# A change to a kernel

A Trainium2 kernel in raw Bass. Each change is traced through the code before it is run; then its result is given, and at the end why.

## The inputs

From the reference program:

~~~python
D_MODEL = 2048
BATCH = 1
SEQ = 256
DEPTH = 1
CHUNK = 64
N_MIXERS = 2
N_RWKV = (DEPTH + N_MIXERS - 1) // N_MIXERS
N_MAMBA = DEPTH // N_MIXERS
RWKV_HEAD = 64
RWKV_HEADS = D_MODEL // RWKV_HEAD
LORA_DECAY = 96
LORA_ICLR = 96
LORA_VALUE = 64
LORA_GATE = 256
GN_EPS = 64e-5
SSM_INNER = 2 * D_MODEL
SSM_HEAD = 64
SSM_HEADS = SSM_INNER // SSM_HEAD
SSM_GROUPS = 8
SSM_HPG = SSM_HEADS // SSM_GROUPS
SSM_STATE = 128
SSM_CONV = 4
SSM_BC = SSM_GROUPS * SSM_STATE
SSM_CONV_DIM = SSM_INNER + 2 * SSM_BC
SSM_PROJ = SSM_INNER + SSM_CONV_DIM + SSM_HEADS
FFN_HIDDEN = 5504
FFN_CONV = 3
RMS_EPS = 1e-6
N_MOD = 6
ATTN_WIDTH = D_MODEL // 2
HEAD_DIM = 64
N_Q_HEADS = ATTN_WIDTH // HEAD_DIM
N_KV_HEADS = 2
GROUP = N_Q_HEADS // N_KV_HEADS
KV_WIDTH = N_KV_HEADS * HEAD_DIM
WINDOW = 128
BLOCK = 128
RNN_WIDTH = D_MODEL - ATTN_WIDTH
RNN_HEAD_DIM = 128
N_RNN_HEADS = RNN_WIDTH // RNN_HEAD_DIM
MIX_WIDTH = ATTN_WIDTH + RNN_WIDTH
D_FF = 4 * D_MODEL
EPS = 1e-6
def setup_inputs(seed=0):
    out = dict(first_inputs(seed))
    for name, value in second_inputs(seed + 1).items():
        if name != "x":
            out[name + "_2"] = value
    return out
def setup_inputs(seed=0):
    import zlib
    import numpy as np
    out = dict(_drawn_inputs(seed))
    spreads = {}
    factors = {'rwkv_w1': 3.418,
     'rwkv_w2': 3.391,
     'rwkv_a0': 2.79,
     'rwkv_ln_b': 8.0,
     'ffn_conv_b': 8.0,
     'rnn_lb_logits_2': 8.0,
     'rnn_norm_gain_2': 2.827,
     'attn_sinks_2': 2.728,
     'attn_out_gain_2': 3.177}
    for name, (base, spread) in spreads.items():
        noise = np.random.default_rng([zlib.crc32(name.encode()), seed]).standard_normal(out[name].shape)
        drawn = base * np.exp(spread * noise) if base else spread * noise
        out[name] = jnp.asarray(drawn.astype(out[name].dtype))
    for name, factor in factors.items():
        out[name] = (out[name] * factor).astype(out[name].dtype)
    return out
~~~

## The kernel

This version passes the check below. Parts that the changes do not touch are left out, as marked.

~~~python
from contextlib import ExitStack
import numpy as np
import concourse.bass as bass
from concourse import mybir
ALU = mybir.AluOpType
ACT = mybir.ActivationFunctionType
AX = mybir.AxisListType.X
F32 = mybir.dt.float32
FR = mybir.dt.float32r
U32 = mybir.dt.uint32
P = 128
T = 256
# ... lines 13 to 40 left out
    at, out = 0, {}
# ... lines 42 to 48 left out
    def up(self, name, by=1):
        self[name] = self.get(name, 0) + by
        return self[name]
class Steps:
    def __init__(self, sem, names):
        self.sem, self.n = sem, len(names)
        self.place = {name: i + 1 for i, name in enumerate(names)}
    def __call__(self, b, name):
        return self.sem, b * self.n + self.place[name]
# ... lines 58 to 63 left out
class Gemm:
    def __init__(self, groups, tile0):
        self.groups, self.tile0 = groups, tile0
        self.first, self.end = groups[0][0]["number"], groups[-1][-1]["number"] + 1
# ... lines 68 to 72 left out
def two_blocks(nc, A):
    ctx = ExitStack()
    with ctx:
        def sem(name):
            return ctx.enter_context(nc.semaphore("s_" + name))
        def sb(stack, name, shape, dt=F32):
            return stack.enter_context(nc.sbuf_tensor(name, shape, dt))
# ... lines 80 to 90 left out
        def plan_gemm(W, segments, k_tiles):
            groups = []
            for segs in segments:
                width = sum(n for _, n in segs) * P
                chunks = []
                for k in range(0, len(k_tiles), 4):
                    ks = k_tiles[k:k + 4]
                    parts, at = [], 0
                    for first, n in segs:
                        src = W[ks[0] * P:(ks[-1] + 1) * P, first * P:(first + n) * P].rearrange(
# ... lines 101 to 116 left out
        g_o = plan_gemm(wo_, quads, list(range(ND)))
# ... lines 118 to 154 left out
        end_s = len(stream)
        for n, c in enumerate(flat(g_o)):
# ... lines 157 to 171 left out
        for gm in [g_r, g_k, g_v, g_o] + [x for p in g_f for x in p] + [g_p, g_o2] + [x for p in g_m for x in p]:
            if gm in (g_r, g_o, g_f[0][0], g_p, g_o2):
# ... lines 174 to 178 left out
                tile_bank.append(b)
                tile_before.append(in_bank.get(b))
                in_bank[b] = i
        s_first, s_x0, s_l1 = sem("first"), sem("x0"), sem("l1")
        s_raw = [sem(f"raw{i}") for i in range(RAWN)]
        s_wh, s_wl, s_used, s_tile = sem("wh"), sem("wl"), sem("used"), sem("tile")
        s_evh, s_acc, s_ev = sem("evh"), sem("acc"), sem("ev")
        s_adp, s_row, s_rowc = sem("adp"), sem("row"), sem("rowc")
        s_ada, s_adamm, s_mod = sem("ada"), sem("adamm"), sem("mod")
        s_bar = sem("bar")
        s_sc, s_bt, s_ga, s_gb = sem("sc"), sem("bt"), sem("ga"), sem("gb")
        s_sq, s_sp, s_sqmm, s_rt, s_rst = sem("sq"), sem("sp"), sem("sqmm"), sem("rt"), sem("rst")
        s_nm, s_h, s_pad, s_sh, s_mix, s_lora, s_lo = (
            sem("nm"), sem("h"), sem("pad"), sem("sh"), sem("mix"), sem("lora"), sem("lo"))
        s_xh, s_xl = sem("xh"), sem("xl")
        s_rs, s_xn, s_pm, s_pg, s_um = sem("rs"), sem("xn"), sem("pm"), sem("pg"), sem("um")
        s_utz, s_ut, s_cv, s_cv1, s_cv2, s_sl, s_gv = (
            sem("utz"), sem("ut"), sem("cv"), sem("cv1"), sem("cv2"), sem("sl"), sem("gv"))
        s_fh, s_fl = sem("fh"), sem("fl")
        s_y0, s_y1, s_y2 = sem("y0"), sem("y1"), sem("y2")
        s_m64, s_lw0, s_lw1, s_z0 = sem("m64"), sem("lw0"), sem("lw1"), sem("z0")
        s_di, s_kdd, s_kz, s_kd, s_vtp, s_vt, s_mk = (
            sem("di"), sem("kdd"), sem("kz"), sem("kd"), sem("vtp"), sem("vt"), sem("mk"))
# ... lines 202 to 208 stand in the diff
        zA = Steps(sem("zA"), "sq lg rs ln".split())
        zV = Steps(sem("zV"), "mean nrm add out".split())
        tP = Steps(sem("tP"), [f"{x}{lv}" for lv in range(6) for x in "wtq" if x != "t" or 0 < lv < 5])
        tV = Steps(sem("tV"), [f"{x}{lv}" for lv in range(6) for x in "wtq" if x != "t" or lv < 5])
        sP = Steps(sem("sP"), "u0 t0 s0 y0 u1 t1 s1 y1 u2 t2 s2 y2 u3 t3 y3".split())
        sA = Steps(sem("sA"), "r0 r1 r2 r3 y1".split())
        sV = Steps(sem("sV"), "u0 stt0 sd0 st0 u1 stt1 sd1 st1 u2 stt2 sd2 u3".split())
        halves_of = [f"L{n}_{i}" for n in range(8) for i in range(2)]
        gP = Steps(sem("gP"), "d0 d1 L0_0 L0_1 it0 it1".split() + halves_of[2:]
                   + "o0 o1 n0 o2 n1 o3 n2 n3 b0 b1 b2 b3".split())
        gA = Steps(sem("gA"), "lb f q g cq1 ck1 it0 it1".split()
                   + [f"{x}{n}" for n in range(2, 7) for x in ("cq", "ck")] + "L5_0 L5_1 cq7 ck7".split()
                   + "L6_0 L6_1 L7_0 L7_1 sq0 sq1 sq2 sq3 rt".split())
        gV = Steps(sem("gV"), "lb0 lb2 lb3 lbr lb4 lb5 ff ky fq e1 d0 d1 q1 k1".split()
                   + [x for n in range(MASKED) for x in (f"L{n}_0", f"L{n}_1", f"e{n + 2}", f"q{n + 2}", f"k{n + 2}")]
                   + "q7 k7 og0 og1 og2 og3 rs rc fin0 fin1 fin2 fin3".split())
        hP = Steps(sem("hP"), "sc tr av".split())
        hA = Steps(sem("hA"), "ex pr pt".split())
        hV = Steps(sem("hV"), "ss mx nm dn rc".split())
        def ada_half_no(number, k):
            return number + 1 if number < EARLY else EARLY + 2 * (number - EARLY) + k + 1
        def ada_done(number):
            return ada_half_no(number, 1)
        chunk_done, n_used = {}, 0
        for gm in [g_r, g_k, g_v, g_o] + [x for p in g_f for x in p] + [g_p, g_o2] + [x for p in g_m for x in p]:
# ... lines 234 to 241 left out
        V = sb(ctx, "V", [P, NVEC])
# ... lines 243 to 256 left out
        pair_yu = ctx.enter_context(nc.psum_tensor("ps45", [P, 2, 512], F32))
        banks += [pair_yu[:, 0, :], pair_yu[:, 1, :]]
        banks += [ctx.enter_context(nc.psum_tensor(f"ps{i}", [P, 512], F32)) for i in range(6, 8)]
        RAW, ACC, WH, WL = {}, {}, {}, {}
        def raw_ring(stack, tag):
            RAW[tag] = sb(stack, f"RAW{tag}", [P, DEPTH[tag], 2048])
            if tag in "asb":
                ACC[tag] = sb(stack, f"ACC{tag}", [P, 1 if tag == "b" else 2, 1024])
        def weight_rings(stack, tag):
            WH[tag] = sb(stack, f"WH{tag}", [P, WN, 2048], FR)
            WL[tag] = sb(stack, f"WL{tag}", [P, WN, 2048], FR)
        st_a = ExitStack()
        HV = sb(st_a, "HV", [P, ND, T + 1])
        TH = sb(st_a, "TH", [96, T])
        AL = sb(st_a, "AL", [96, T])
        SG = sb(st_a, "SG", [P, 2, T])
        K = sb(st_a, "K", [P, ND, T])
        W2 = sb(st_a, "W2", [96, 256])
        A2 = sb(st_a, "A2", [96, 256])
        st_raw = ExitStack()
        raw_ring(st_raw, "a")
        st_r = ExitStack()
        XA = sb(st_r, "XA", [P, ND, 2 * T], FR)
        weight_rings(st_r, "a")
# ... lines 281 to 287 stand in the diff
        TS = sb(st_s, "TS", [P, 8, 64])
        WS = sb(st_s, "WS", [P, 8, 64])
        QSS = [sb(st_s, f"QS{q}", [P, 8, 64]) for q in range(2)]
        ST = sb(st_s, "ST", [P, 2, 64])
        STT = XX[:, 3, 0:P].rearrange("p (i n) -> p i n", i=2)
        SD = sb(st_s, "SD", [P, 2, 128])
# ... lines 294 to 299 stand in the diff
        RS = RST[:, :].rearrange("p (m n) -> p m n", m=4)
        Y1s = [MX[:, 2 * q:2 * q + 2, :].rearrange("p i t -> p (i t)") for q in range(2)]
        Y2 = XX[:, 0:2, :].rearrange("p i t -> p (i t)")
        st_f = ExitStack()
        FA = sb(st_f, "FA", [P, 15, 2 * T], FR)
        UT = sb(st_f, "UT", [P, 4, T + 2])
        CVR = sb(st_f, "CVR", [P, 4, T])
        st_f.close()
        st_c = ExitStack()
        PJ = sb(st_c, "PJ", [P, NP_, T])
        st_b = ExitStack()
        raw_ring(st_b, "b")
        XB = sb(st_b, "XB", [P, ND, 2 * T], FR)
        weight_rings(st_b, "b")
        st_b.close()
        st_e = ExitStack()
        KY = sb(st_e, "KY", [P, 8, T])
        FQ = sb(st_e, "FQ", [P, 8, T])
        AM = sb(st_e, "AM", [P, 16, P])
        IT = sb(st_e, "IT", [P, 16, P])
        AU = sb(st_e, "AU", [P, 8, P])
        HN = sb(st_e, "HN", [P, 16])
        st_e.close()
# ... lines 323 to 452 left out
        ROUND = [("a", "z"), ("a", "a"), ("e", "m1"), ("a", "n"), ("e", "v"), ("p", "w"), ("a", "bt0"),
                 ("a", "bt1"), ("a", "g0"), ("a", "g1"), ("a", "g2"), ("a", "g3"), ("e", "g"), ("a", "bb"),
                 ("a", "bv")]
        READER = {"z": (aA, "s1"), "a": (aA, "a1"), "n": (aV, "max"), "bt0": (aA, "bkt0"),
                  "bt1": (aA, "bkt1"), "g0": (aV, "gm0"), "g1": (aV, "gm1"), "g2": (aV, "gm2"), "g3": (aV, "gm3"),
                  "bb": (aV, "bo"), "bv": (aA, "uv1"), "m1": (zV, "mean"), "v": (zA, "lg"),
# ... lines 459 to 474 left out
        def a_bank(b, name):
            return side_bank["a", b, name]
# ... lines 477 to 519 left out
        def g8(x):
            return x.rearrange("p (m n) -> p m n", m=8)
        AT_STATS = {(1, 0): (0, 1, 2), (1, 1): (3, 4, 5), (2, 0): (6, 7)}
        first_banks = [tile_bank[g_o2.tile0 + t] for t in range(4)]
        o_banks = [banks[b][:, :] for b in range(7) if b not in first_banks]
        b_banks = o_banks + [banks[7][:, :]]
        f_uses = []
        for (a, a_end), (f1, f2) in zip(thirds, g_f):
            for g, chunks in enumerate(f1.groups):
                i0 = a + 2 * g
                f_uses.append((i0, min(2, a_end - i0)))
        ring_of = [("a", 0, end_r, None), ("s", end_r, end_s, (s_bar, 4)), ("b", end_s, end_p, (s_bar, 8)),
                   ("d", end_p, end_m, (s_tile, g_p.tile_end))]
        def tag_of(i):
            return next(tag for tag, lo, hi, _ in ring_of if lo <= i < hi)
        def acc_of(tag, piece):
            return ACC[tag][:, 0 if tag == "b" else piece % 2, :]
        slot_of, landed, seen = [], [], [0] * RAWN
        for tag, lo, hi, _ in ring_of:
            for i in range(lo, hi):
                slot = (i - lo) % DEPTH[tag]
                slot_of.append(slot)
                seen[slot] += 16 * len(stream[i]["parts"])
# ... lines 543 to 551 stand in the diff
                            sp.wait_ge(s_ada, ada_done(old["number"]))
                            if old["number"] < EARLY:
                                sp.wait_ge(s_adp, old["number"] + 1)
                        else:
                            sp.wait_ge(s_wl, old["number"] + 1)
                    for dst, src in stream[i]["parts"]:
                        sp.dma_start(dst(RAW[tag], slot_of[i]), src).then_inc(s_raw[slot_of[i]], 16)
            for q in range(4):
                sp.wait_ge(s_xn, 3 * ND + 4 * q + 4)
                sp.dma_start(A["out"][:, 4 * q:4 * q + 4, :], X[:, 4 * q:4 * q + 4, :]).then_inc(s_out, 16)
            sp.wait_ge(s_out, 64)
        def tensor_program(pe):
            tally = Tally()
            at = [0]
            last7 = [None]
            def take7():
                if last7[0] is not None:
                    pe.wait_ge(*last7[0])
            def early_half(i):
                item = stream[i]
                piece, kc = item["piece"], item["kc"]
                if kc == 0 and piece == 1:
                    take7()
# ... lines 575 to 582 left out
            def early_rows(piece):
                pe.wait_ge(s_ada, ada_done(8 * piece + 7))
# ... lines 585 to 589 left out
            def early_column(piece):
# ... lines 591 to 596 left out
                mm.then_inc(s_adamm, 1)
# ... lines 598 to 608 left out
            def walk_to(end):
                while at[0] < end:
# ... lines 611 to 614 left out
                    elif item["kind"] == "ada" and item["kc"] == 7:
                        piece = item["piece"]
                        pe.wait_ge(s_ada, ada_done(item["number"]))
# ... lines 618 to 621 left out
                        mm.then_inc(s_adamm, 1)
                        last7[0] = (s_mod, piece + 1)
            def walk(number):
                walk_to(place[number] + 1)
# ... lines 626 to 637 left out
            def rms(stage, n, first=0):
                for j in range(first, n):
# ... lines 640 to 693 left out
            def side(r):
                b = r + 1 if r < 7 else None
                e = r - 2 if r > 1 else None
                if b is not None:
# ... lines 698 to 704 left out
                    mm.then_inc(aP.sem, 1)
# ... lines 706 to 709 left out
                    mm.then_inc(aP.sem, 1)
# ... lines 711 to 714 left out
                if b is not None:
                    pe.wait_ge(*aA(b, "sq"))
                    pe.matmul(take("a", b, "n")[:, :], blk, kp[:, :], start=True, stop=True).then_inc(aP.sem, 1)
                yield
                if e is not None:
                    pe.wait_ge(*zA(e, "sq"))
                    pe.matmul(take("e", e, "v")[:, :], blk, Y2, start=True, stop=True).then_inc(zP.sem, 1)
                yield
                if r in (2, 4, 6, 8):
                    piece = 5 + r // 2
                    bank = take("p", r, "w")
                    pe.wait_ge(s_ada, ada_done(8 * piece + 7))
# ... lines 727 to 729 left out
                    mm.then_inc(s_adamm, 1)
                yield
                yield
                if b is not None:
                    pe.wait_ge(*aV(b, "bk"))
                    for gg in range(2):
# ... lines 736 to 738 left out
                        mm.then_inc(aP.sem, 1)
                    yield
                    pe.wait_ge(*aV(b, "ar0"))
                    for gg in range(2):
                        bank = [take("a", b, f"g{2 * gg + h}") for h in range(2)]
                        for m in range(4):
                            for h in range(2):
# ... lines 746 to 748 left out
                                if m == 3:
                                    mm.then_inc(aP.sem, 1)
                        yield
                if e is not None:
                    pe.wait_ge(s_lw1, 16 * e + 16)
                    bank = take("e", e, "g")
                    for i in range(2):
                        for k in range(2):
                            mm = pe.matmul(bank[:, i * T:(i + 1) * T], G2[:, k, i * P:(i + 1) * P], SG[:, k, :],
                                           start=(k == 0), stop=(k == 1))
                    mm.then_inc(zP.sem, 1)
                if b is not None:
                    pe.wait_ge(*aV(b, "bo1"))
                    pe.matmul(take("a", b, "bb")[:, :], blk, BO[:, :], start=True, stop=True).then_inc(aP.sem, 1)
                    bank = take("a", b, "bv")
# ... lines 764 to 766 left out
                    mm.then_inc(aP.sem, 1)
                yield
            def stage_t(b):
                GM, QS = sets[b % 3]["GM"], QSS[b % 2]
                pe.wait_ge(*aV(b, "gm3"))
                if b:
                    pe.wait_ge(*tV(b - 1, "q5"))
                for lv in range(6):
                    if lv:
                        pe.wait_ge(*tV(b, f"t{lv - 1}"))
# ... lines 777 to 782 left out
                    pe.wait_ge(*tV(b, f"w{lv}"))
                    if lv:
                        pe.wait_ge(*tV(b, f"q{lv - 1}"))
# ... lines 786 to 797 left out
            def stage_s(b):
# ... lines 799 to 801 left out
                pe.wait_ge(*aA(b, "uv1"))
                pe.wait_ge(*aG(b, "zu"))
                pe.wait_ge(*aV(b, "gm3"))
                for c in range(4):
# ... lines 806 to 819 left out
                    mm.then_inc(sP.sem, 1)
                    yield
                    pe.wait_ge(*sA(b, f"r{c}"))
                    if c == 0:
                        pe.wait_ge(*tV(b, "q5"))
# ... lines 825 to 829 left out
                    mm.then_inc(sP.sem, 1)
                    yield
                    pe.wait_ge(*sV(b, f"u{c}"))
                    if c < 3:
                        pe.wait_ge(*aA(b, "bkt1"))
# ... lines 835 to 839 left out
                        mm.then_inc(sP.sem, 1)
# ... lines 841 to 849 left out
                    mm.then_inc(sP.sem, 1)
                    yield
            def heads():
                for n in range(66):
# ... lines 854 to 871 left out
                    if n % 4 == 1 and h:
# ... lines 873 to 878 left out
                        bo = banks[7]
                        pe.matmul(bo[o, 0:P], VT[:, 0, d], PT[:, sl, 0:P], start=True, stop=True)
                        pe.matmul(bo[o, P:2 * P], VT[:, 0, d], PT[:, sl, P:2 * P], start=True, stop=False)
                        pe.matmul(bo[o, P:2 * P], VT[:, 1, d], PT[:, sl, 2 * P:3 * P], start=False,
# ... lines 883 to 913 left out
            def hgrn():
# ... lines 915 to 953 left out
                for step in range(5):
# ... lines 955 to 965 left out
                    if step:
                        pe.wait_ge(*gA(0, f"sq{step - 1}"))
# ... lines 968 to 1029 left out
            at[0] = end_s
            barrier(pe, tally)
            lim = g_p.end
            gemm(g_o, xb, lambda k: (s_xl, split_at["o"] + k + 1), lim, hook=stat_behind("o"))
# ... lines 1034 to 1048 left out
            for f1, f2 in g_m:
                first, final = f1 is g_m[0][0], f2 is g_m[-1][1]
                gemm(f1, xd, lambda k: (s_xl, split_at["m"] + k + 1), lim, stage="m" if first else None)
# ... lines 1052 to 1055 left out
        def scalar_program(act):
            tally = Tally()
            at = [0]
            def walk(number):
                while at[0] <= place[number]:
                    i = at[0]
                    item = stream[i]
                    at[0] += 1
                    if item["kind"] == "w":
                        n, size, tag = item["number"], item["size"], tag_of(i)
                        act.wait_ge(*landed[i])
                        if n >= WN:
                            act.wait_ge(*chunk_done[n - WN])
                        act.activation(WH[tag][:, n % WN, 0:size], RAW[tag][:, slot_of[i], 0:size],
                                       ACT.Copy).then_inc(s_wh, 1)
# ... lines 1071 to 1075 left out
            def root(stage):
                act.wait_ge(s_sqmm, sum_end[stage])
                act.activation(rst(stage), banks[7][:, 0:T], ACT.Sqrt, scale=1.0 / (P * n_sq[stage]),
# ... lines 1079 to 1084 left out
            def squared(stage, gm, j, n_pg):
# ... lines 1086 to 1088 left out
                act.activation(R[:, j, :], R[:, j, :], ACT.Copy, scale=GB[:, j:j + 1]).then_inc(s_rs, 1)
# ... lines 1090 to 1097 left out
            def residual(stage, gm, first):
                for j in range(first, ND):
                    square_of(stage, gm, j)
                root(stage)
                for j in range(12, ND):
                    act.activation(R[:, j, :], R[:, j, :], ACT.Copy, scale=GB[:, j:j + 1]).then_inc(s_rs, 1)
            def raw_norm(stage, behind, dst, gain, first):
                for j in range(ND):
                    if j in (5, 9):
                        walk(first + j // 4 + 1)
                    act.wait_ge(s_xn, xn_at[behind] + j // 2 * 2 + 2)
                    act.activation(dst(j)[:, 0:T], X[:, j, :], ACT.Copy, scale=vec(gain, j, 1)).then_inc(s_xh, 1)
                    square(stage, j, X[:, j, :])
            def gemm(gm, limit, evac, hook=None, evac_first=()):
                for g, chunks in enumerate(gm.groups):
                    for ci, ch in enumerate(chunks):
                        walk(min(ch["number"] + 2, limit - 1))
# ... lines 1115 to 1149 left out
            def prenorm(stage, dst, scale, bias, first):
                for j in range(ND):
                    if j in (8, 12):
                        walk(first + j // 4)
                    i = (mx_at[stage] + j) % 4
                    act.wait_ge(s_nm, nm_at[stage] + j + 1)
                    act.activation(MX[:, i, :], MX[:, i, :], ACT.Identity, scale=scale(j),
# ... lines 1157 to 1159 left out
            def side(r):
                b = r + 1 if r < 7 else None
                e = r - 2 if r > 1 else None
                if b is not None:
                    s, j0 = sets[b % 3], 2 * b
                    BKT, UV = s["BKT"], s["UV"]
                    if b:
                        act.wait_ge(*aV(b - 1, "bo1"))
                    for i in range(2):
                        a = act.activation(b2(kk)[:, i, :], K[:, j0 + i, :], ACT.Copy, scale=vec("rwkv_k_k", j0 + i, 1))
                    a.then_inc(aA.sem, 1)
                    act.wait_ge(*aA(b, "kk"))
                    act.activation(kp[:, :], kk[:, :], ACT.Square).then_inc(aA.sem, 1)
                    act.wait_ge(*aP(b, "z"))
                    for i in range(2):
                        a = act.activation(b2(sig)[:, i, :], a_bank(b, "z")[:, i * T:(i + 1) * T], ACT.Sigmoid,
                                           bias=vec("rwkv_w0", j0 + i, 1))
                    a.then_inc(aA.sem, 1)
                    act.wait_ge(*aP(b, "a"))
                    for i in range(2):
                        a = act.activation(b2(a_)[:, i, :], a_bank(b, "a")[:, i * T:(i + 1) * T], ACT.Sigmoid,
                                           bias=vec("rwkv_a0", j0 + i, 1))
                    a.then_inc(aA.sem, 1)
                yield
                if e is not None:
# ... lines 1185 to 1207 stand in the diff
                    act.activation(Y2, e_bank(e, "v")[:, :], ACT.Ln, scale=1.0 / 64, bias=cst("eps_head")).then_inc(
                        zA.sem, 1)
                    act.wait_ge(*zA(e, "lg"))
                    act.activation(Y2, Y2, ACT.Exp, scale=-0.5).then_inc(zA.sem, 1)
                yield
                yield
                if e is not None:
                    y, k0 = Y1s[e % 2], 2 * e
                    act.wait_ge(*zV(e, "nrm"))
                    for i in range(2):
                        yi = y[:, i * T:(i + 1) * T]
                        a = act.activation(yi, yi, ACT.Identity, scale=vec("rwkv_ln_w", k0 + i, 1),
                                           bias=vec("rwkv_ln_b", k0 + i, 1))
                    a.then_inc(zA.sem, 1)
                yield
                if b is not None:
                    if b > 2:
                        act.wait_ge(*sP(b - 3, "y3"))
                    for gg in range(2):
                        act.wait_ge(*aP(b, f"bt{gg}"))
                        act.activation(BKT[:, 4 * gg:4 * gg + 4, :], b4(a_bank(b, f"bt{gg}")),
                                       ACT.Copy).then_inc(aA.sem, 1)
                    yield
                    yield
                    yield
                    bvv = b4(a_bank(b, "bv"))
                    act.wait_ge(*aP(b, "bv"))
                    act.activation(UV[0:64, :, 0, :], bvv[0:64], ACT.Copy)
                    act.activation(UV[64:128, :, 1, :], bvv[64:128], ACT.Copy).then_inc(aA.sem, 1)
                yield
            def stage_s(b):
                for c in range(4):
# ... lines 1240 to 1242 left out
                    act.wait_ge(*sP(b, f"u{c}"))
# ... lines 1244 to 1247 left out
                act.wait_ge(*sP(b, "y3"))
# ... lines 1249 to 1252 left out
            def heads():
                for n in range(66):
                    h = n // 4
                    sl = h % 2
                    if n % 4 == 0 and h < 16:
                        sm = SM[:, h, :]
                        act.wait_ge(*hV(h, "nm"))
                        act.activation(SS[:, sl, 0:128], SS[:, sl, 0:128], ACT.Exp, bias=sm[:, 0:1],
                                       accum_out=sm[:, 2:3])
                        act.activation(SS[:, sl, 128:384], SS[:, sl, 128:384], ACT.Exp, bias=sm[:, 1:2],
                                       accum_out=sm[:, 3:4])
                        act.activation(sm[:, 4:6], sm[:, 0:2], ACT.Exp,
                                       bias=vec("attn_sinks_2", h, 1)).then_inc(hA.sem, 1)
                    if n % 4 == 1:
                        if h < 16:
                            sm = SM[:, h, :]
                            act.wait_ge(*hV(h, "rc"))
                            act.activation(SS[:, sl, 0:128], SS[:, sl, 0:128], ACT.Copy, scale=sm[:, 6:7])
                            act.activation(SS[:, sl, 128:384], SS[:, sl, 128:384], ACT.Copy,
                                           scale=sm[:, 7:8]).then_inc(hA.sem, 1)
# ... lines 1273 to 1281 left out
            def gained(j):
                act.wait_ge(s_nm, nm_at["at"] + j + 1)
                act.activation(R[:, j, :], MX[:, (mx_at["at"] + j) % 4, :], ACT.Copy,
                               scale=vec("attn_out_gain_2", j, 1)).then_inc(s_h, 1)
            def beside_p():
                slots = heads()
                def hook(g, ci, ch):
# ... lines 1289 to 1300 left out
                    if g == 6 and ci == 1:
                        act.wait_ge(*gV(0, "lb2"))
                        act.activation(LB[:, :, 1:3], LB[:, :, 1:3], ACT.Exp).then_inc(gA.sem, 1)
# ... lines 1304 to 1320 left out
            def hgrn():
# ... lines 1322 to 1358 left out
                walk(g_o2.first)
                copies(4)
                copies(5)
                walk(g_o2.first + 1)
# ... lines 1363 to 1387 left out
                act.wait_ge(*gV(0, "rs"))
                act.activation(HN[:, :], HN[:, :], ACT.Sqrt).then_inc(gA.sem, 1)
                walk(g_o2.first + 2)
# ... lines 1391 to 1398 left out
            def h_tile(j):
                act.wait_ge(s_gb, 1 + j // 8)
                act.wait_ge(s_nm, nm_at["x"] + j + 1)
                act.activation(HV[:, j, 1:T + 1], MX[:, mx_no("x", j) % 4, :], ACT.Identity, scale=GA[:, j:j + 1],
# ... lines 1403 to 1411 left out
            h_tile(0)
            h_tile(1)
            for j in range(6):
                if j == 4:
                    row_copy(2)
                h_tile(j + 2)
                xa_hi("r", j)
            walk(0)
            xa_hi("r", 6)
            walk(1)
            row_copy(3)
            xa_hi("r", 7)
            h_tile(8)
            h_tile(9)
            for j in range(8, ND):
                if j in (10, 13):
                    walk(2 + j // 13)
                if j < ND - 2:
                    h_tile(j + 2)
                xa_hi("r", j)
            gemm(g_r, g_v.end, evac_to(to_r), mix_hook("k"), evac_first=(3,))
            gemm(g_k, g_v.end, evac_to(to_k), mix_hook("v"), evac_first=(3,))
            gemm(g_v, g_v.end, evac_to(to_v))
# ... lines 1435 to 1445 stand in the diff
            act.wait_ge(s_gb, 3)
            prenorm("f", xb, lambda j: GA[:, j:j + 1], lambda j: MOD[:, 48 + j:48 + j + 1], g_f[0][0].first)
            n_ut, n_val, group, f2_end = 0, 0, 0, None
            act.wait_ge(s_utz, 1)
            for f1, f2 in g_f:
                for g, chunks in enumerate(f1.groups):
                    for ch in chunks:
                        walk(min(ch["number"] + 2, lim - 1))
                    i0, nt = f_uses[group]
                    group += 1
                    for t in range(2 * nt):
                        i, u = f1.base[g] + t, (n_ut + t) % 4
                        act.wait_ge(s_tile, i + 1)
                        if n_ut + t >= 4:
                            act.wait_ge(s_cv2, n_ut + t - 3)
                        act.activation(UT[:, u, 2:T + 2], banks[tile_bank[i]][:, 0:T], ACT.Copy).then_inc(s_evh, 1)
                    if n_val:
                        act.wait_ge(s_fl, n_val)
                    for t in range(2 * nt):
                        i, u = f1.base[g] + t, (n_ut + t) % 4
                        tile = i0 + t if t < nt else NF + i0 + t - nt
                        act.wait_ge(s_ev, i + 1)
                        act.activation(CVR[:, u, :], UT[:, u, 2:T + 2], ACT.Identity,
                                       scale=V[:, cwo + 172 + tile:cwo + 172 + tile + 1],
# ... lines 1470 to 1487 left out
            raw_norm("p", "f2", xb, "mix_pre_gain_2", g_p.first)
# ... lines 1489 to 1497 left out
            raw_norm("m", "o2", xd, "mlp_pre_gain_2", g_m[0][0].first)
            n_um, f2_end = 0, None
            for f1, f2 in g_m:
                for g, chunks in enumerate(f1.groups):
                    for ch in chunks:
                        walk(min(ch["number"] + 2, lim - 1))
# ... lines 1504 to 1521 left out
        def vector_program(dve):
# ... lines 1523 to 1525 left out
            def ada_finish(now=None):
                while unread and (now is None or unread[0][1] + 3 <= now):
                    piece = unread.pop(0)[0]
                    dve.wait_ge(s_adamm, piece + 1)
# ... lines 1530 to 1532 left out
            def ada_half(i, k):
# ... lines 1534 to 1538 left out
                if j:
                    dve.wait_ge(s_ada, ada_half_no(stream[i]["number"], k) - 1)
                    dve.scalar_tensor_tensor(out=acc, in0=src, scalar=SC[:, j:j + 1], in1=acc, op0=ALU.mult,
                                             op1=ALU.add).then_inc(s_ada, 1)
                else:
                    if piece > 1:
                        dve.wait_ge(s_adamm, piece if tag == "b" else piece - 1)
                    dve.tensor_scalar(acc, src, SC[:, j:j + 1], None, ALU.mult).then_inc(s_ada, 1)
# ... lines 1547 to 1564 left out
            def walk(number):
                walk_to(place[number] + 1)
# ... lines 1567 to 1577 left out
            def gemm(gm, limit, evac, hook=None, evac_first=()):
                for g, chunks in enumerate(gm.groups):
                    for ci, ch in enumerate(chunks):
# ... lines 1581 to 1585 left out
                        walk(min(ch["number"] + 2, limit - 1))
# ... lines 1587 to 1599 left out
            def accumulate(gm, g, first, end):
                for t in range(first, end):
# ... lines 1602 to 1655 left out
            def residual(stage, lo=None, first=None):
                rms(stage)
                for jj in range(8 + (2 if lo else 1)):
# ... lines 1659 to 1668 left out
                    if lo and jj in (4, 6):
                        walk(first + jj // 2)
                    if lo and jj > 1:
                        lo(2 * jj - 4)
                        lo(2 * jj - 3)
            def raw_lo(stage, dst, gain):
                def lo(j):
# ... lines 1676 to 1679 left out
                return lo
            def prenorm(stage, dst, first):
                rms(stage)
                def lo(j):
# ... lines 1684 to 1686 left out
                for j in range(ND + 2):
# ... lines 1688 to 1690 left out
                        dve.tensor_tensor(MX[:, u % 4, :], X[:, j, :], RST[:, :], ALU.mult).then_inc(s_nm, 1)
                    if j > 1:
                        lo(j - 2)
                    if j in (10, 14):
                        walk(first + j // 4)
            def split_all(stage, dst):
                for j in range(ND):
                    dve.wait_ge(s_xh, split_at[stage] + j + 1)
                    dve.tensor_tensor(dst(j)[:, T:2 * T], R[:, j, :], dst(j)[:, 0:T].bitcast(F32),
                                      ALU.subtract).then_inc(s_xl, 1)
            def side(r):
                b = r + 1 if r < 7 else None
                e = r - 2 if r > 1 else None
                yield
                if e is not None:
                    y, k0 = Y1s[e % 2], 2 * e
                    dve.wait_ge(*zP(e, "m1"))
                    dve.scalar_tensor_tensor(out=y, in0=e_bank(e, "m1")[:, :], scalar=-1.0 / 64, in1=y, op0=ALU.mult,
                                             op1=ALU.add).then_inc(zV.sem, 1)
                if b is not None:
                    s, j0 = sets[b % 3], 2 * b
                    AR, GM, BO, DM, DC = s["AR"], s["GM"], s["BO"], s["DM"], s["DC"]
                    dve.wait_ge(*aA(b, "s1"))
# ... lines 1714 to 1724 stand in the diff
                                      blk[:, None, 0:128:64].to_broadcast([P, 8, 2]), ALU.mult)
                    dve.tensor_copy(DC[:, :, None], ends)
                    if b > 2:
                        dve.wait_ge(*sP(b - 3, "y3"))
                    dve.tensor_tensor(AR[:, :, 64:128], R[:, j0:j0 + 2, :].rearrange("p i (c t) -> p (i c) t", c=4),
                                      b8(pp), ALU.mult).then_inc(aV.sem, 1)
                yield
                if b is not None:
                    dve.wait_ge(*aA(b, "rs"))
                    dve.tensor_tensor(kk[:, :], kk[:, :], sig[:, :], ALU.mult).then_inc(aV.sem, 1)
                if r in (2, 4, 6, 8):
                    piece = 5 + r // 2
                    dve.wait_ge(s_adamm, piece + 1)
                    dve.tensor_tensor(MOD[:, 8 * piece:8 * piece + 8], side_bank["p", r, "w"][:, 0:8],
                                      BT[:, 8 * piece:8 * piece + 8], ALU.add).then_inc(s_mod, 1)
                yield
                if b is not None:
                    dve.wait_ge(*aA(b, "pm"))
                    dve.wait_ge(*aV(b, "kkn"))
                    dve.scalar_tensor_tensor(out=AR[:, :, 0:64], in0=b8(kk), scalar=-1.0, in1=b8(pm), op0=ALU.mult,
                                             op1=ALU.mult).then_inc(aV.sem, 1)
                    dve.wait_ge(*aG(b, "ka"))
                    dve.wait_ge(*aA(b, "cu"))
                    if b:
                        dve.wait_ge(*aP(b - 1, "g3"))
                    dve.tensor_tensor(bkv[:, :, 1:3, :], halves(sig), halves(cum), ALU.mult).then_inc(aV.sem, 1)
                    dve.wait_ge(*aG(b, "kp"))
                    dve.tensor_tensor(bkv[:, :, 0:4:3, :], halves(kp), halves(cum), ALU.mult).then_inc(aV.sem, 1)
                if e is not None:
                    dve.wait_ge(*zA(e, "rs"))
# ... lines 1755 to 1759 left out
                if b is not None:
                    if e is not None:
                        dve.wait_ge(*zV(e, "add"))
                    for i in range(2):
                        d = dve.scalar_tensor_tensor(out=b2(BO)[:, i, :], in0=R[:, j0 + i, :],
                                                     scalar=vec("rwkv_r_k", j0 + i, 1), in1=b2(kp)[:, i, :],
                                                     op0=ALU.mult, op1=ALU.mult)
                    d.then_inc(aV.sem, 1)
                    yield
                    for gg in range(2):
                        yield
                        for h in range(2):
                            dve.wait_ge(*aP(b, f"g{2 * gg + h}"))
                            dve.tensor_tensor(GM[:, 8 * gg + h:8 * gg + 8:2, :], b4(a_bank(b, f"g{2 * gg + h}")),
                                              gmask[:, None, :].to_broadcast([P, 4, 128]), ALU.mult).then_inc(aV.sem, 1)
# ... lines 1775 to 1779 left out
                if b is not None:
                    dve.wait_ge(*aP(b, "bb"))
                    dve.tensor_tensor(b2(BO), b2(a_bank(b, "bb")), HV[:, j0:j0 + 2, 1:T + 1],
                                      ALU.mult).then_inc(aV.sem, 1)
                yield
            def stage_t(b):
                QS = QSS[b % 2]
                wide = istack[:, None, None, :].to_broadcast([P, 2, 4, 64])
                for lv in range(6):
# ... lines 1789 to 1791 left out
                    dve.tensor_tensor(two4(WS), pair_all(pair_wt), mask, ALU.mult).then_inc(tV.sem, 1)
                    if lv == 0:
                        dve.wait_ge(*tV(b, "w0"))
                        dve.tensor_tensor(two4(TS), two4(WS), wide, ALU.add).then_inc(tV.sem, 1)
                    yield
                    if 0 < lv < 5:
                        dve.wait_ge(*tP(b, f"t{lv}"))
                        dve.tensor_tensor(two4(TS), pair_all(pair_wt), two4(TS), ALU.add).then_inc(tV.sem, 1)
                    dve.wait_ge(*tP(b, f"q{lv}"))
                    if lv == 0 and b > 1:
                        dve.wait_ge(*sP(b - 2, "y3"))
                    dve.tensor_tensor(two4(QS), pair_all(pair_q), two4(QS) if lv else wide,
                                      ALU.add).then_inc(tV.sem, 1)
                yield
            def stage_s(b):
# ... lines 1807 to 1809 left out
                for c in range(4):
# ... lines 1811 to 1815 left out
                    dve.wait_ge(*sP(b, f"t{c}"))
# ... lines 1817 to 1819 left out
                    if c < 3:
                        dec = s["DC"][:, c:8:4, None].to_broadcast([P, 2, 64])
                        dm = s["DM"][:, c:8:4, :, None].to_broadcast([P, 2, 2, 64])
                        dve.wait_ge(*sP(b, f"s{c}"))
# ... lines 1824 to 1828 left out
                        dve.wait_ge(*sP(b, f"y{c}"))
# ... lines 1830 to 1971 left out
            def hgrn():
# ... lines 1973 to 1980 left out
                def lo(j):
# ... lines 1982 to 1984 left out
                def gated(step):
                    o = R[:, 8 + 2 * step:10 + 2 * step, :]
                    dve.wait_ge(*gA(0, f"sq{step}"))
# ... lines 1988 to 1995 left out
                walk(g_o2.first)
                for j in range(4):
                    lo(j)
                gated(0)
                for step in range(1, 4):
                    if step < 3:
                        lo(2 + 2 * step)
                        lo(3 + 2 * step)
# ... lines 2004 to 2008 left out
                walk(g_o2.first + 1)
# ... lines 2010 to 2014 left out
                for j in range(8, ND):
                    lo(j)
# ... lines 2017 to 2021 left out
            walk_to(8)
            root("x")
            walk_to(17)
            ada_finish()
            first_gain(0)
            dve.wait_ge(s_rst, rms_no["x"] + 1)
            x_normed(0)
            x_normed(1)
            for j in range(8):
                walk_to(WINDOW[j])
                first_mixes(j)
            ada_finish()
            first_gain(1)
            for j in range(8, ND):
                if j in (10, 13):
                    walk(2 + j // 13)
                first_mixes(j)
            xa_lo("r", ND - 1)
            gemm(g_r, g_v.end, evac_to(to_r), mix_hook("k"), evac_first=(3,))
            gemm(g_k, g_v.end, evac_to(to_k), mix_hook("v"), evac_first=(3,))
            gemm(g_v, g_v.end, evac_to(to_v))
            ada_finish()
            barrier(dve, tally)
# ... lines 2045 to 2053 stand in the diff
            dve.wait_ge(s_mod, 6)
            gates(vec("norm_mix_post"), MOD[:, 32:48])
            gemm(g_o, lim, evac_to(to_r))
            residual("o")
            dve.wait_ge(s_mod, 10)
            dve.tensor_scalar(GA[:, :], MOD[:, 64:80], 1.0, None, ALU.add).then_inc(s_ga, 1)
            dve.wait_ge(s_ga, 3)
            dve.tensor_tensor(GA[:, :], GA[:, :], vec("norm_ffn_pre"), ALU.mult).then_inc(s_gb, 1)
            prenorm("f", xb, g_f[0][0].first)
            n_ut, n_val, group = 0, 0, 0
            for f1, f2 in g_f:
                for g, chunks in enumerate(f1.groups):
                    for ch in chunks:
                        walk(min(ch["number"] + 2, lim - 1))
                    i0, nt = f_uses[group]
                    group += 1
                    for t in range(2 * nt):
                        i, u = f1.base[g] + t, (n_ut + t) % 4
                        dve.wait_ge(s_evh, tally.up("evh"))
                        dve.tensor_tensor(UT[:, u, 2:T + 2], banks[tile_bank[i]][:, T:2 * T], UT[:, u, 2:T + 2],
                                          ALU.add).then_inc(s_ev, 1)
                    for t in range(2 * nt):
                        u = (n_ut + t) % 4
                        y = CVR[:, u, :]
# ... lines 2078 to 2102 left out
            residual("f2", raw_lo("p", xb, "mix_pre_gain_2"), g_p.first)
# ... lines 2104 to 2114 left out
            residual("o2", raw_lo("m", xd, "mlp_pre_gain_2"), g_m[0][0].first)
            n_um = 0
            for f1, f2 in g_m:
                for g, chunks in enumerate(f1.groups):
                    for ch in chunks:
                        walk(min(ch["number"] + 2, lim - 1))
# ... lines 2121 to 2145 left out
        def gpsimd_program(pool):
# ... lines 2147 to 2164 left out
            def load_g(b):
                src = A["rwkv_g2"][0, :, 256 * b:256 * b + 256].rearrange("(i p) n -> p i n", p=P)
                pool.dma_start(G2[:, :, :], src).then_inc(s_lw1, 16)
            def side(r):
                b = r + 1 if r < 7 else None
                e = r - 2 if r > 1 else None
                if b is not None:
                    j0, UV = 2 * b, sets[b % 3]["UV"]
                    if b < 7:
                        pool.wait_ge(*aP(b, "a"))
                        load_wa(b + 1)
                    pool.wait_ge(*aV(b, "cum"))
                    pool.tensor_tensor(pm[:, :], cum[:, :], sig[:, :], ALU.subtract).then_inc(aG.sem, 1)
                    pool.wait_ge(*aA(b, "kp0"))
                    pool.tensor_tensor(b2(kp), K[:, j0:j0 + 2, :], b2(kp), ALU.mult).then_inc(aG.sem, 1)
                    pool.wait_ge(*aV(b, "kkn"))
                    pool.tensor_tensor(sig[:, :], kk[:, :], a_[:, :], ALU.mult).then_inc(aG.sem, 1)
                    if b > 2:
                        pool.wait_ge(*sP(b - 3, "y3"))
                    pool.wait_ge(*aG(b, "ka"))
                    pool.memset(UV[64:128, :, 0, :], 0.0).then_inc(aG.sem, 1)
                    pool.wait_ge(*aG(b, "zu0"))
                    pool.memset(UV[0:64, :, 1, :], 0.0).then_inc(aG.sem, 1)
# ... lines 2188 to 2233 left out
        at, n = COFF[name]
# ... lines 2235 to 2292 left out
~~~

## The check

Each version is built for the chip and then run in the instruction-level simulator with its race detector on. The run must end, and the outputs must be finite and agree with the reference within bounds. A version can fail by a data race, a semaphore race, a deadlock, NaN or inf, wrong values, a read of memory that it has not written, or a refusal by the build. The simulator fills memory that was never written with NaN and refuses most reads of bytes that still belong to an earlier tile.

## Change 1, to the kernel above

~~~diff
--- before.py
+++ after.py
@@ -202,7 +202,7 @@
         s_ps, s_at = sem("ps"), sem("at")
         s_out, s_pn = sem("out"), sem("pn")
         aP = Steps(sem("aP"), "z a n bt0 bt1 g0 g1 g2 g3 bb bv".split())
-        aA = Steps(sem("aA"), "kk sq s1 a1 pp pm cu kp0 lg rs bkt0 bkt1 uv1".split())
+        aA = Steps(sem("aA"), "kk sq s1 a1 lg pp pm cu rs kp0 bkt0 bkt1 uv1".split())
         aV = Steps(sem("aV"), "cum max ar1 kkn ar0 bk1 bk bo1 gm0 gm1 gm2 gm3 bo".split())
         aG = Steps(sem("aG"), "pm kp ka zu0 zu".split())
         zP = Steps(sem("zP"), "m1 v g".split())
@@ -281,7 +281,6 @@
         st_r.close()
         st_raw.close()
         st_s = ExitStack()
-        G2 = sb(st_s, "G2", [P, 2, 256])
         M64 = XX[:, 2, :]
         sig, cum, pm, pp, a_, kk, kp = [sb(st_s, f"b{i}", [P, 512]) for i in range(7)]
         BK = sb(st_s, "BK", [P, 8, 128])
@@ -294,6 +293,7 @@
         sets = [{n: sb(st_s, f"{n}{q}", shape) for n, shape in (
             ("AR", [P, 8, 128]), ("GM", [P, 16, 128]), ("BKT", [P, 8, 128]), ("UV", [P, 4, 2, 128]),
             ("BO", [P, 512]), ("DM", [P, 8, 2]), ("DC", [P, 8]))} for q in range(3)]
+        G2 = sb(st_s, "G2", [P, 2, 256])
         raw_ring(st_s, "s")
         st_s.close()
         st_a.close()
@@ -543,9 +543,18 @@
                 landed.append((s_raw[slot], seen[slot]))
         def sync_program(sp):
             for tag, lo, hi, free in ring_of:
-                if free:
+                if free and tag != "b":
                     sp.wait_ge(*free)
                 for i in range(lo, hi):
+                    if tag == "b" and i == lo:
+                        sp.wait_ge(*aP(7, "bv"))
+                        sp.wait_ge(*aA(7, "uv1"))
+                        sp.wait_ge(*aV(7, "bo"))
+                        sp.wait_ge(*aG(7, "zu"))
+                    if tag == "b" and i == lo + 1:
+                        sp.wait_ge(*tV(7, "q5"))
+                    if tag == "b" and i == lo + 2:
+                        sp.wait_ge(*free)
                     if i >= lo + DEPTH[tag]:
                         old = stream[i - DEPTH[tag]]
                         if old["kind"] == "ada":
@@ -1185,23 +1194,20 @@
                     act.wait_ge(*zV(e, "mean"))
                     act.activation(Y2, Y1s[e % 2], ACT.Square).then_inc(zA.sem, 1)
                 if b is not None:
-                    act.wait_ge(*aV(b, "cum"))
+                    act.wait_ge(*aV(b, "max"))
+                    act.activation(kp[:, :], kp[:, :], ACT.Ln).then_inc(aA.sem, 1)
                     act.activation(pp[:, :], cum[:, :], ACT.Exp, scale=-KAPPA).then_inc(aA.sem, 1)
                     act.wait_ge(*aG(b, "pm"))
                     act.activation(pm[:, :], pm[:, :], ACT.Exp, scale=-KAPPA).then_inc(aA.sem, 1)
                     act.activation(cum[:, :], cum[:, :], ACT.Exp, scale=KAPPA).then_inc(aA.sem, 1)
-                    act.wait_ge(*aP(b, "n"))
-                    act.wait_ge(*aA(b, "a1"))
+                    act.wait_ge(*aA(b, "lg"))
+                    act.activation(sig[:, :], kp[:, :], ACT.Exp, scale=-0.5).then_inc(aA.sem, 1)
+                    act.wait_ge(*aA(b, "rs"))
                     for i in range(2):
                         a = act.activation(b2(kp)[:, i, :], b2(a_)[:, i, :], ACT.Identity,
                                            scale=vec("rwkv_k_a", j0 + i, 1), bias=OMKA[:, j0 + i:j0 + i + 1])
                     a.then_inc(aA.sem, 1)
                 yield
-                if b is not None:
-                    act.wait_ge(*aV(b, "max"))
-                    act.activation(sig[:, :], sig[:, :], ACT.Ln).then_inc(aA.sem, 1)
-                    act.wait_ge(*aA(b, "lg"))
-                    act.activation(sig[:, :], sig[:, :], ACT.Exp, scale=-0.5).then_inc(aA.sem, 1)
                 yield
                 if e is not None:
                     act.wait_ge(*zP(e, "v"))
@@ -1435,11 +1441,16 @@
             barrier(act, tally)
             weave(side(-1))
             for r in range(10):
+                if r == 9:
+                    act.wait_ge(*sP(5, "y3"))
+                    walk(g_o.first + 1)
                 weave(stage_s(r - 1) if 0 < r < 9 else None, side(r))
             barrier(act, tally)
             lim = g_p.end
             for j in range(ND):
                 act.activation(XB[:, j, 0:T], R[:, j, :], ACT.Copy).then_inc(s_xh, 1)
+                if j == 7:
+                    walk(g_o.first + 2)
             gemm(g_o, lim, evac_to(to_r, "o"), squared_behind("o", g_o, 1))
             residual("o", g_o, 15)
             rms("f", [X[:, j, :] for j in range(ND)], lambda j: (s_xn, xn_at["o"] + j // 2 * 2 + 2))
@@ -1714,11 +1725,10 @@
                     for i in range(2):
                         d = dve.tensor_tensor_scan(b2(cum)[:, i, :], M64, b2(sig)[:, i, :], 0.0, ALU.mult, ALU.add)
                     d.then_inc(aV.sem, 1)
+                    dve.wait_ge(*aP(b, "n"))
+                    dve.tensor_scalar(kp[:, :], a_bank(b, "n")[:, :], 1e-24, None, ALU.max).then_inc(aV.sem, 1)
                 yield
                 if b is not None:
-                    dve.wait_ge(*aP(b, "n"))
-                    dve.wait_ge(*aG(b, "pm"))
-                    dve.tensor_scalar(sig[:, :], a_bank(b, "n")[:, :], 1e-24, None, ALU.max).then_inc(aV.sem, 1)
                     ends = b8(pp)[:, :, 63:64]
                     dve.wait_ge(*aA(b, "pp"))
                     dve.tensor_tensor(DM[:, :, :], ends.to_broadcast([P, 8, 2]),
@@ -2045,9 +2055,13 @@
             dve.wait_ge(s_m64, 16)
             weave(side(-1))
             for r in range(10):
+                if r == 9:
+                    at[0] = end_s
+                    dve.wait_ge(s_ada, ada_done(8 * 9 + 7))
+                    dve.wait_ge(s_adamm, 10)
+                    walk(g_o.first + 1)
                 weave(stage_t(r) if r < 8 else None, stage_s(r - 1) if 0 < r < 9 else None, side(r),
                       ada_round(r) if r < 8 else None)
-            at[0] = end_s
             barrier(dve, tally)
             lim = g_p.end
             split_all("o", xb)
~~~

### Trace

1. The diff in order.
 - `aA` is reordered to kk sq s1 a1 lg pp pm cu rs kp0 bkt0 bkt1 uv1.
 - `G2` moves from the front of `st_s` to just before `RAWs`.
 - `sync_program`: the "b" ring no longer starts at `(s_bar, 8)`. Item lo waits aP(7,"bv"), aA(7,"uv1"), aV(7,"bo") and aG(7,"zu"); lo+1 waits tV(7,"q5"); lo+2 waits the barrier. It touches `RAWb` and `s_raw[0]`, `s_raw[1]`.
 - ACT `side`: Ln runs on `kp` instead of `sig`, earlier, and `sig` is written by Exp.
 - ACT rounds: `walk(g_o.first + 1)` at r == 9, and one more walk at j == 7.
 - DVE `side`: max writes `kp` right after the scan, and the aG "pm" wait goes.
 - DVE rounds: at r == 9, `at[0] = end_s`, waits on `s_ada` and `s_adamm`, then a walk.

2. Does the `aA` list match issue order? ACT issues kk, sq, s1, a1, then Ln (lg), pp, pm, cu, Exp (rs), Identity (kp0), and later bkt0, bkt1, uv1. That is the new list, thirteen places. The removed a1 wait before kp0 is covered: kp0 now waits rs, place 9, and a1 is place 4 on the same semaphore.

3. Is `kp` safe as scratch? ACT Square writes it (sq). PE reads it for "n" after sq. DVE waits aP(b,"n") and overwrites it (max). ACT waits max, does Ln, waits lg, reads it into `sig`, waits rs, and overwrites it (kp0). The previous round's readers finished before kk(b), through `aV(b - 1, "bo1")`. This chain closes.

4. Is `sig` safe? Exp overwrites it after the scan (cum precedes max) and after the Pool subtraction, because ACT waited aG(b,"pm") ahead of it. DVE kkn waits aA "rs". Pool overwrites `sig` only after kkn. The dropped DVE wait on aG "pm" guarded a write of `sig` that DVE no longer makes.

5. Can the earlier max lock up? DVE now waits aP(b,"n") before its second yield. PE "n" needs aA "sq", which ACT issues in its first slot, and a bank whose reader is an earlier one. ACT waits max in its second slot. No printed wait closes a cycle.

6. Where does `RAWb` lie? Relative to `st_a`: HV 16448, TH 1024, AL 1024, SG 2048, K 16384, W2 and A2 2048 together end at 38976. With `G2` gone, seven 2048-byte buffers end at 53312, BK at 57408, TS at 59456, WS at 61504, the two QS at 65600, ST and SD at 67136. Each set is 22624 bytes, so the sets end at 135008 and `G2` at 137056. `NP_` and `DEPTH["b"]` are in left-out lines. If PJ were 42 tiles (43008 bytes), slot 0 would cover 43008..51200 (cum to kk) and slot 1 51200..59392 (kk tail, kp, BK, TS). The new waits at lo and lo+1 fit the last uses of those. The printed lines show no overlap fault here, though the exact placement is not decided by them.

7. Weight planes at r == 9: ACT first passes stage_s(7), whose own wait is sP(7,"y3"), and then waits sP(5,"y3"). DVE waits for ada_done(79) and `s_adamm` 10 before writing `WLb`, which covers its reads of `RAWs` and PE's reads of ACC. No fault is established from the printed layout.

8. Do the semaphores tolerate the early start? `slot = (i - lo) % DEPTH[tag]` restarts at 0 for every ring, while `s_raw[slot]` and `seen[slot]` run on across rings. The first "b" item therefore increments `s_raw[0]`, the semaphore that also counts slot 0 of the "s" ring. Previously `(s_bar, 8)` put every "s" consumer before that increment.

9. What is still unconsumed when "b" item 0 may go? Rounds 0..7 run `ada_round`. PE reads pieces 6, 7, 8, 9 at r = 2, 4, 6, 8, each after ada_done(8*piece+7). Four pieces of eight chunks over eight rounds is four per round: offsets 0..3 in round 0, 12..15 in round 3, 28..31 in round 7. The body of `ada_round` is left out, but its calls and the PE deadlines agree.

10. Which "s" items are known finished? Issuing offset 31 requires offset 31-D consumed, D being the "s" depth. The last slot-0 offset is 31 for D=1, 30 for D=2, 30 for D=3, 28 for D=4. Each is above 31-D, so the ring wait never covers it.

11. Do the four new waits cover it? For b = 7 they belong to r = 6, since `b = r + 1`. aV(7,"bo") is a round-6 DVE increment; aP "bv", aA "uv1" and aG "zu" are round-6 increments too. Piece 9's final chunks are consumed in round 7. tV(7,"q5") stands only at "b" item 1, behind item 0. The DVE wait on ada_done(79) at r == 9 holds DVE, not SP.

12. Follow D=2. Offset 30's DMA is issued after offset 28 is consumed and adds to `s_raw[0]`. Offset 31 is issued after 29. "b" item 0 follows at once and also adds 16 per part to `s_raw[0]`. DVE's wait for offset 30 is `s_raw[0] >= seen`. Increments from both transfers are in flight, so some of the new one can stand in for missing ones of the old. Does one SP queue order them? The Trainium skill's DMA page ("DMA: Bandwidth & Descriptors") says completion is not FIFO per issuing engine, and that two in-flight DMAs sharing a semaphore can satisfy the earlier wait before its data has landed. The suspicion stands. Slot 1 has the same shape: tV(7,"q5") does not name the last slot-1 ada item.

13. Ranking: the operand changes of steps 2 to 5 close and no deadlock shows. The fault met first is the unordered increment of `s_raw[0]` by the first "b" transfer against the wait for the last slot-0 "s" item. It follows from missing ordering at every depth tried. A stale ada read would be its consequence. The forecast is a semaphore race; the leftover doubt is how strictly the detector treats same-queue transfers and what the left-out `ada_round` consumes.

Verdict before the run: it fails with a semaphore race (chance of passing: 25 in 100).

### Result

The version failed with a semaphore race.

~~~text
SemaphoreRace: DVE (I-6824) waits for semaphore $103 s_raw0 >= 640, which can be met by SP (I-332) (incremented it to 640) and also by SP (I-339) (incremented it to 656): on hardware the wait may pass after either.
~~~

## Trying a fix

Steps 8 to 12 found it. The message's `s_raw0 >= 640` is DVE's wait for a late "s" item landed by I-332; I-339, likely "b" item `lo`, raises it to 656. SP must first wait for `ada_done(8 * 9 + 7)`; placed at `lo`, that also covers `s_raw[1]` at `lo + 1`.

~~~diff
--- before.py
+++ after.py
@@ -548,4 +548,5 @@
                 for i in range(lo, hi):
                     if tag == "b" and i == lo:
+                        sp.wait_ge(s_ada, ada_done(8 * 9 + 7))
                         sp.wait_ge(*aP(7, "bv"))
                         sp.wait_ge(*aA(7, "uv1"))
~~~

DVE increments `s_ada` only after its landing waits, so with `ada_done(79)` seen, no "s" wait remains open when "b" raises `s_raw[0]` or `s_raw[1]`. No cycle is expected, since rounds 0 to 7 need no "b" data. Later `s_ada` increments come after the counted ones. The main doubt is a hidden overlap: the round 9 walks write weight planes while `G2` or `BO` may still be read, and the left-out sizes decide that. Chance of passing: 64 in 100.

The patched version passed the check.

The run confirms that the one added wait removes the reported race and that no deadlock or hidden overlap shows in the check; the patched version was not run on a chip. The patch cures the fault and keeps the prefetch ahead of the barrier. It gives up a little overlap: "b" item `lo` now waits for the last "s" item, where the last one of its own slot would do. The same line serves `lo + 1`, because SP issues in order. The doubt about `G2` and `BO` rested on left-out sizes. That DVE increments `s_ada` only after its landing waits also rests on left-out lines, those of `ada_half`; the passing run agrees with it.

## Why change 1 failed

The rule that decides the case is that of a wait for at least a count: an increment that the wait did not count must be ordered after the wait, or after the increments that it counted. The message shows an increment ordered after neither.

In the kernel before the change, `(s_bar, 8)` gave that order. A chip is exposed too: the Trainium skill's page "DMA: Bandwidth & Descriptors" says early engine completions of a second in-flight DMA can fill the count, leaving the first one's data stale.

The trace in hindsight. The forecast was right. Steps 8, 10, 11 and 12 decided it. Recounted: the sets take 22624 bytes each, `G2` ends at 137056, and the last slot-0 offset exceeds 31-D for D = 1 to 4, if the "s" ring holds 32 items, which left-out lines decide. Step 6 used a guessed 42 tiles for PJ and an unprinted "b" depth; steps 9 and 11 leaned on the left-out body of `ada_round`; step 12 chose D=2. The result settles the doubt in step 13 about transfers from one SP queue, for these two: the checker does not treat the increments of `s_raw[0]` by I-332 and I-339 as ordered. The patched version's wait also covers the slot-1 case named in step 12.

To carry over. When a prefetch is moved ahead of a barrier and its ring reuses an earlier ring's DMA semaphores, check that the new waits cover the earlier ring's last waits on those semaphores, or the increments that those waits count, and not only the last uses of the destination bytes.
